# A change to a kernel

A Trainium2 kernel in raw Bass. Each change is traced through the code before it is run; then its result is given, and at the end why.

## The inputs

From the reference program:

~~~python
D_MODEL = 1024
BATCH = 1
SEQ = 256
DEPTH = 2
CTX_LEN = 256
GRID_W = 64
RET_HEADS = 4
RET_DK = 128
RET_DV = 128
RET_W = RET_HEADS * RET_DV
RET_CHUNK = 128
NA_HEADS = 8
NA_DH = 64
NA_W = NA_HEADS * NA_DH
NA_WIN_ROWS = 8
NA_WIN_COLS = 16
NA_ROW_BLOCK = 8
GQA_HEADS = 8
GQA_KV_HEADS = 2
GQA_DH = 64
GQA_W = GQA_HEADS * GQA_DH
GQA_KV_W = GQA_KV_HEADS * GQA_DH
Q_BLOCK = 128
ROPE_THETA = 10000.0
EPS = 1e-6
N_BRANCH = 3
IN_SPLITS = (RET_W, RET_W, RET_W, RET_W, NA_W, NA_W, NA_W, NA_W, GQA_W, GQA_KV_W, GQA_KV_W, GQA_W, N_BRANCH * D_MODEL)
IN_COLS = 4 * RET_W + 4 * NA_W + 2 * GQA_W + 2 * GQA_KV_W + N_BRANCH * D_MODEL
N_MIXERS = 2
N_A = (DEPTH + 1) // 2
N_B = DEPTH // 2
D_FF = 2816
LRU_WIDTH = D_MODEL
LRU_HEADS = 16
LRU_HEAD_DIM = LRU_WIDTH // LRU_HEADS
LRU_C = 8.0
CONV_WIDTH = 4
SG_WIDTH = D_MODEL
SG_HEADS = 8
SG_HEAD_DIM = SG_WIDTH // SG_HEADS
CHUNK = 128
NORM_EPS = 1e-6
_drawn_inputs = setup_inputs
def setup_inputs(seed=0):
    out = dict(first_inputs(seed))
    for name, value in second_inputs(seed + 1).items():
        if name != "x":
            out[name + "_2"] = value
    return out
def setup_inputs(seed=0):
    import zlib
    import numpy as np
    out = dict(_drawn_inputs(seed))
    spreads = {}
    factors = {'norm_w': 2.894,
     'ret_gn_w': 5.487,
     'na_rpb': 8.0,
     'q_norm_w': 8.0,
     'k_norm_w': 8.0,
     'rec_gate_a_b_2': 60.81,
     'rec_gate_x_b_2': 32.919,
     'sg_v_norm_2': 3.601}
    for name, (base, spread) in spreads.items():
        noise = np.random.default_rng([zlib.crc32(name.encode()), seed]).standard_normal(out[name].shape)
        drawn = base * np.exp(spread * noise) if base else spread * noise
        out[name] = jnp.asarray(drawn.astype(out[name].dtype))
    for name, factor in factors.items():
        out[name] = (out[name] * factor).astype(out[name].dtype)
    return out
~~~

## The kernel

This version passes the check below. Parts that the changes do not touch are left out, as marked.

~~~python
from contextlib import ExitStack
import numpy as np
import concourse.bass as bass
from concourse import mybir
F32 = mybir.dt.float32
F32R = mybir.dt.float32r
ALU = mybir.AluOpType
ACT = mybir.ActivationFunctionType
AX_X = mybir.AxisListType.X
P = 128
D = 1024
KC = D // P
SEQ = 256
BOTH = 2 * SEQ
DEPTH = 2
GRID_W = 64
# ... lines 17 to 20 left out
DH = 64
# ... lines 22 to 24 left out
EPS = 1e-6
RAW = 6
SPLIT = 3
AHEAD = 2
IN_AT = dict(zip(
    "rq rk rv rg nq nk nv ng gq gk gv gg mg".split(),
    np.cumsum([0, 512, 512, 512, 512, 512, 512, 512, 512, 512, 128, 128, 512]).tolist(),
))
# ... lines 33 to 56 stand in the diff
                out += [("mg", layer, 2 * q), ("mg", layer, 2 * q + 1), ("w_ret_o", layer, q)]
# ... lines 58 to 60 left out
    for layer in range(DEPTH):
# ... lines 62 to 74 left out
NT = len(TILES)
# ... lines 76 to 84 left out
        cols = slice(P * n, P * n + P)
        if kind == "ada":
            out[t] = a["ada_w"][layer][P * which[1]:P * which[1] + P, D * n:D * n + D]
        elif kind in ("gq", "gg"):
            out[t] = column_tile(a["w_in"][layer], IN_AT[kind] + GQA_COLS[n])
        elif kind in IN_AT:
# ... lines 91 to 93 left out
        elif kind in ("w_na_o", "w_ret_o"):
# ... lines 95 to 97 left out
        elif kind in ("ffn_g", "ffn_u"):
# ... lines 99 to 125 left out
def lay_out_params(a):
    rows = {
# ... lines 128 to 136 left out
        "rec_gate_x_b": by_partition(a["rec_gate_x_b_2"].reshape(1, -1)),
# ... lines 138 to 150 stand in the diff
    pos = np.where(((p % DH) < 32)[:, None], (t // GRID_W)[None], (t % GRID_W)[None]).astype(np.float32)
    ang = (pos * freqs[p % 16][:, None]).astype(np.float32)
    sign = np.where(p % 32 < 16, -1.0, 1.0)[:, None]
# ... lines 154 to 162 stand in the diff
    return np.concatenate([rows[n].astype(np.float32) for n, _ in CONSTS], axis=1)
def lay_out_bias(rpb):
    pad = np.pad(rpb, ((0, 0), (0, 0), (0, 0), (GRID_W - 16, GRID_W - 16)))
    shifted = np.stack([pad[..., GRID_W - 1 - q:2 * GRID_W - 1 - q] for q in range(GRID_W)], axis=3)
    by_row = np.stack([shifted[:, :, 5 - r:11 - r] for r in range(2)], axis=2)
# ... lines 168 to 180 stand in the diff
        self.br, self.branch, self.c, self.cols = br, branch, c, cols
        self.dc, self.evac, self.f, self.first_half = dc, evac, f, first_half
        self.g, self.gate, self.h, self.half_n = g, gate, h, half_n
        self.hp, self.j, self.job, self.k = hp, j, job, k
        self.key_at, self.keys, self.layer, self.live = key_at, keys, layer, live
        self.m, self.m_n, self.mixer, self.norm = m, m_n, mixer, norm
        self.o_use, self.outs, self.part, self.s_use = o_use, outs, part, s_use
        self.slot, self.sq, self.src, self.t = slot, sq, src, t
        self.t_use, self.t_uses, self.tile, self.turn = t_use, t_uses, tile, turn
        self.u, self.up, self.what = u, up, what
class Schedule:
    def __init__(self):
        self.steps = []
        self.counts = {}
        self.uses = {}
        self.tile = 0
        self.half = 0
        self.background = []
        self.due = []
        self.section = None
        self.bn = 0
    def count(self, kind):
        n = self.counts.get(kind, 0)
        self.counts[kind] = n + 1
        return n
    def use(self, bank):
        n = self.uses.get(bank, 0)
        self.uses[bank] = n + 1
        return n
    def add(self, kind, **fields):
        step = Step(kind=kind, n=self.count(kind), **fields)
        self.steps.append(step)
        return step
# ... lines 214 to 216 left out
    def fill(self, slots=1):
# ... lines 218 to 223 left out
    def later(self, parts, add_step):
        self.due.append([parts, add_step])
# ... lines 226 to 233 left out
    def product(self, what, src, n, blocks=KC, parts=(3, 3, 2), **fields):
        kind = TILES[self.tile][0]
        assert kind == what, (kind, what, self.tile)
        first_half = blocks < KC and self.half == 0
        job = Step(kind="job", n=self.use("G"), tile=self.tile, src=src, cols=n, blocks=blocks, what=what,
                   first_half=first_half, half_n=self.count("half") if first_half else None, **fields)
        base = 0 if blocks == KC else 4 * self.half
        if base == 0:
            self.split_ahead(self.tile)
        at = 0
# ... lines 244 to 253 left out
def schedule_layer(s, layer, h_norm):
    live = BOTH if layer == 0 else SEQ
    blocks = live // P
    groups = []
    first = {"h": h_norm}
# ... lines 259 to 261 left out
        return s.product(what, n=n, **src())
# ... lines 263 to 265 left out
        job = proj(name, BOTH)
# ... lines 267 to 275 left out
        job = proj(name, live)
# ... lines 277 to 279 left out
        g.slot = g.n % 2
# ... lines 281 to 283 left out
        units = []
# ... lines 285 to 292 left out
        g.units = units
        g.last_unit = units[-1]
        def slot(i):
            def run():
                if i < len(units):
                    u = units[i]
                    u.s_use = s.use("S")
                    s.add("scores", u=u)
                if 0 <= i - 1 < len(units):
                    u = units[i - 1]
                    u.t_use = s.use("T")
                    s.add("turn_probs", u=u)
                if 0 <= i - 2 < len(units):
                    u = units[i - 2]
                    u.o_use = s.use("O")
                    s.add("values", u=u)
            return run
        slots = [slot(i) for i in range(len(units) + 2)]
# ... lines 311 to 315 left out
    def turn_out(g):
        g.out = s.add("turn_out", g=g, m=s.use("M"))
    def retention_units(g):
        def decay():
            g.decay = s.add("decay", g=g)
        def slot(j):
            def run():
                cols = live if j >= 2 else SEQ
                st = s.add("ret_scores", g=g, j=j, cols=cols, s_use=s.use("S"))
                g.last_scores = st
            return run
# ... lines 327 to 333 stand in the diff
        key("nk", g)
        value("nv", g)
        query("nq", g)
        gate("ng", g)
# ... lines 338 to 344 stand in the diff
            ada_tile(s, section, k)
        del ada[:count]
# ... lines 347 to 359 left out
    def merge(branch, q, last_out):
        br = ("na", "ret", "gqa").index(branch)
        mg = []
# ... lines 363 to 368 stand in the diff
            job = s.product(f"w_{branch}_o", n=live, src=f"o_{branch}", blocks=4, norm=None, parts=None,
                            outs=last_out)
            st = s.add("merge", job=job, dc=dc, br=br, gate=mg[i], cols=live,
                       add_n=s.count("add") if br else None, m_n=s.count("m") if br == 2 else None)
            merged["mg"][dc % 2] = st
    na = [g for g in groups if g.branch == "na"]
# ... lines 375 to 379 left out
    def norm_job(name, g, what, n):
# ... lines 381 to 388 stand in the diff
                g.k_rot = rot
            else:
# ... lines 391 to 397 stand in the diff
        norm_job("gq", g, "query", live)
# ... lines 399 to 409 left out
    norm = new_norm(s, live if layer == 0 else SEQ)
    for dc in range(KC):
        job = s.product("w_out", n=live, src="m", norm=None)
# ... lines 413 to 415 left out
        norm.cols = BOTH
    return norm
def ada_tile(s, section, k):
# ... lines 419 to 424 left out
    if k == KC - 1:
# ... lines 426 to 428 left out
        def turn():
            done.m = s.use("M")
# ... lines 431 to 437 stand in the diff
    norm.units.append(st)
# ... lines 439 to 444 left out
    split = norm.how == "ada"
    st = s.add("normed", norm=norm, k=k, f=s.count("f") if split or norm.how == "out" else None,
               h=s.count("h") if split else None, t_use=s.use("T") if norm.how == "out" else None)
    norm.chunks.append(st)
    return st
def build_schedule():
# ... lines 451 to 457 left out
    norm = new_norm(s, BOTH)
# ... lines 459 to 476 stand in the diff
        follow(s, norm, q, [None] * (2 * q) + ups)
    for layer in range(DEPTH):
        norm = schedule_ffn(s, norm, "h", ("mix_norm", layer))
# ... lines 480 to 492 stand in the diff
    ups = []
# ... lines 494 to 499 left out
def schedule_recurrent(s, norm, weight):
# ... lines 501 to 507 stand in the diff
    s.add("rec_gates", c=KC - 1, s_use=s.use("S"))
    for n in range(KC):
        job = s.product("rec_y", n=SEQ, src="h", norm=None)
# ... lines 511 to 526 left out
def schedule_spatial(s, norm, weight):
# ... lines 528 to 530 left out
    def mix(c):
        s.add("sg_mix", c=c, turn=turns[c], s_use=s.use("S"))
    vnorm = new_norm(s, SEQ, "v", ("sg_v_norm", 0))
# ... lines 534 to 547 stand in the diff
# ... lines 548 to 555 left out
    norm = new_norm(s, SEQ, "h", weight)
    ups = []
    for n in range(KC):
        job = s.product(what, n=SEQ, src="mix", norm=None, mixer=mixer)
# ... lines 560 to 567 left out
def block_kernel(nc, weights, params, consts, tokens, rpb, gate_a, gate_x, spatial, spatial_b, out):
# ... lines 569 to 571 left out
    with ctx:
        def sb(name, shape, dt=F32, stack=None):
            return (stack or ctx).enter_context(nc.sbuf_tensor(name, shape, dt))
        def sem(name):
            return ctx.enter_context(nc.semaphore(name))
# ... lines 577 to 586 left out
        ada = sb("ada", [P, DEPTH, 24, 2])
# ... lines 588 to 593 stand in the diff
        lam = sb("lam", [P, 3, KC])
        square = sb("square", [P, 2, BOTH])
# ... lines 596 to 600 left out
        def C_(name):
            at = CONST_AT[name]
            return con[:, at:at + dict(CONSTS)[name]]
# ... lines 604 to 610 left out
        bias = hb("bias", [P, 2, 2, 6 * GRID_W])
# ... lines 612 to 624 left out
        head_rows = k_s
# ... lines 626 to 629 left out
        hb("reserved", [P, 8 * BOTH + 6 * BOTH + 12 * P + BOTH])
        half_tanh, head_sq = scaled[:, 0, :], scaled[:, 1, :]
        merge_tanh = hb("merge_tanh", [P, 2, BOTH])
        ada_rows = merge_tanh[0:4, :, :].rearrange("p a b -> p (a b)")
        work = hb("work", [P, 4, BOTH])
        probs, probs_t = work[:, 0:2, :], work[:, 2:4, :]
        abs_dif = hb("abs_dif", [P, 3 * P])
# ... lines 637 to 640 left out
# ... lines 641 to 646 stand in the diff
# ... lines 647 to 667 left out
        bank = [ctx.enter_context(nc.psum_tensor(f"bank{i}", [P, 512], F32)) for i in range(8)]
        G, S, T, O, M = bank[0:2], bank[2:4], bank[4:6], bank[6], bank[7]
# ... lines 670 to 678 left out
        m_full, m_free = sem("m_full"), sem("m_free")
# ... lines 680 to 686 stand in the diff
# ... lines 687 to 690 left out
# ... lines 691 to 697 stand in the diff
# ... lines 698 to 732 left out
        def rstd_of(norm):
            return scaled[:, 1, 0:SEQ] if norm.how == "v" else rstd[:, 0:norm.cols]
        def g_buf(g, which):
            if which == "q":
                return q_s[:, g.slot, :]
            if g.branch in ("gqa", "gqa_kv"):
                return k_g[:, :] if which == "k" else v_g[:, :, :]
            return k_s[:, g.slot, :] if which == "k" else v_s[:, g.slot, :, :]
# ... lines 741 to 773 left out
        def _(pool):
# ... lines 775 to 799 left out
            def ret_out_step(st):
                nb = st.g.blocks
                pool.wait_ge(bn_step, st.bn_at + 2 * nb + 1)
# ... lines 803 to 809 stand in the diff
# ... lines 810 to 814 left out
            def spatial_weights_step(st):
# ... lines 816 to 821 stand in the diff
                pool.wait_ge(squared, st.n + 1)
                n = st.blocks * st.norm.cols
                if st.add_n:
                    pool.wait_ge(sq_added, st.add_n)
                pool.tensor_tensor(sum_sq[:, 0:n], sum_sq[:, 0:n], square_of(st), ALU.add).then_inc(sq_added, 1)
# ... lines 827 to 833 stand in the diff
# ... lines 834 to 840 left out
            def mixer_parameters(st):
                if st.n % 2:
                    return
                pool.wait_ge(h_lo_ready, st.norm.chunks[KC - 1].h + 1)
                if st.n == 0:
                    pool.memset(gate_w[:, :, :, :], 0.0).then_inc(mix_zero, 1)
                    pool.wait_ge(mix_zero, 1)
                    for i, w in enumerate((gate_a, gate_x)):
                        halves = w.rearrange("(n two) i j -> two i n j", two=2)
                        for j in range(2):
                            at = slice(DH * j, DH * j + DH)
                            pool.dma_start(gate_w[at, i, :, at], halves[j]).then_inc(mix_landed, 16)
                else:
                    pool.dma_start(ws[:, :, :], spatial.rearrange("h p q -> p h q")).then_inc(mix_landed, 16)
                    rows = spatial_b.rearrange("h p -> (h p)").partition_broadcast(P)
                    pool.dma_start(ws_b[:, :, :].rearrange("p h q -> p (h q)"), rows).then_inc(mix_landed, 16)
# ... lines 857 to 860 left out
            def rec_root_step(st):
                pool.wait_ge(root_out, st.n + 1)
# ... lines 863 to 869 stand in the diff
                if st.kind == "scores" and st.u.bias:
# ... lines 871 to 874 left out
        def _(act):
# ... lines 876 to 898 left out
            def ada_rows_step(st):
                u = st.u
                if u.n:
                    act.wait_ge(m_full, last["section"].m + 1)
                last["section"] = u
                for j, use in enumerate(u.t_uses):
                    if j == 0:
                        act.wait_ge(t_full, use + 1)
                    else:
                        act.wait_ge(tile_used, u.tile + 1)
                    nc.scalar.activation(ada_rows[:, 512 * j:512 * j + 512], T[use % 2][0:4, :], ACT.Copy)\
                        .then_inc(t_free[use % 2], 1)
            def split(t, r, t_static=None):
                base = 0 if r is None else r * RAW
                act.wait_ge(raw_landed[t % RAW], 16 * (t // RAW + 1) if r is None else r * 16 + 16 * (t // RAW + 1))
                if t >= SPLIT:
                    act.wait_ge(tile_used, base + (t - SPLIT + 1))
                nc.scalar.activation(w_hi[:, t % SPLIT, :], raw[:, t % RAW, :], ACT.Copy).then_inc(hi_ready, 1)
            def turn_in_step(st):
# ... lines 918 to 920 left out
                nc.scalar.activation(x[:, st.k, :], T[st.t_use % 2][:, :], ACT.Copy).then_inc(t_free[st.t_use % 2], 1)
            def square_step(st):
                act.wait_ge(*residual_ready(st.up, st.k))
                if st.add_n is not None and st.add_n >= 2:
                    act.wait_ge(sq_added, st.add_n - 1)
                c, n = st.norm.cols, st.blocks
# ... lines 927 to 936 stand in the diff
# ... lines 937 to 1013 left out
            def head_evacuate_step(st):
                n = st.cols
                act.wait_ge(*complete(st.job))
                if st.n >= 1:
                    act.wait_ge(rot_done, st.n)
                nc.scalar.activation(head_rows[:, st.n % 2, 0:n], G[st.job.n % 2][:, 0:n], ACT.Copy)\
# ... lines 1020 to 1029 stand in the diff
                    cnt = 0 if r is None else r * 2
                    act.wait_ge(gate_scaled, cnt + (FC * f + i + 1))
                    nc.scalar.activation(silu_g[:, i % 2, :], silu_g[:, i % 2, :], ACT.Silu).then_inc(silu_ready, 1)
                def hid(i, r=None):
                    cnt = 0 if r is None else r * 2
                    act.wait_ge(hid_ready, cnt + (FC * f + i + 1))
                    nc.scalar.activation(hid_hi[:, i % 2, :], hidden[:, i % 2, :], ACT.Copy).then_inc(hid_hi_ready, 1)
                def round_(i, r=None):
# ... lines 1038 to 1041 left out
                    silu(i + 1, r)
# ... lines 1043 to 1049 stand in the diff
                peeled = 2 if t0 + 3 * FC == NT else 0
# ... lines 1051 to 1095 left out
            def sg_turn_step(st):
                act.wait_ge(t_full, st.t_use + 1)
                nc.scalar.activation(sg_vt[:, st.c % 2, :], T[st.t_use % 2][:, 0:SEQ], ACT.Copy)\
# ... lines 1099 to 1109 stand in the diff
            for st in steps:
# ... lines 1111 to 1113 left out
        def _(dve):
# ... lines 1115 to 1140 left out
            def ada_turn_step(st):
# ... lines 1142 to 1146 left out
                dve.tensor_tensor(ada[:, u.layer, KC * u.c:KC * u.c + KC, :],
                                  M[:, 0:2 * KC].rearrange("p (k j) -> p k j", j=2), b, ALU.add).then_inc(m_free, 1)
# ... lines 1149 to 1151 left out
            def ada_scale_step(st):
                at = PARAM_AT["norm_w"] + KC * st.layer
                dve.wait_ge(m_free, ada_m[st.layer])
                for j in range(2):
                    dve.scalar_tensor_tensor(out=ada_a[:, :, j], in0=ada[:, st.layer, KC:2 * KC, j], scalar=1.0,
# ... lines 1157 to 1164 stand in the diff
                dve.wait_ge(h_hi_ready, st.h + 1)
                dve.scalar_tensor_tensor(out=h_lo[:, k, 0:SEQ], in0=x[:, k, 0:SEQ], scalar=norm_weight(st.norm, k),
                                         in1=h_hi[:, k, 0:SEQ].bitcast(F32), op0=ALU.mult, op1=ALU.subtract)\
# ... lines 1168 to 1174 stand in the diff
# ... lines 1175 to 1180 left out
# ... lines 1181 to 1187 stand in the diff
                    if k == 0:
# ... lines 1189 to 1307 left out
            def ret_out_step(st):
# ... lines 1309 to 1316 left out
                dve.tensor_scalar(ret_rs[:, 0:nb], mean_var[:, 0:nb, 1], EPS, None, ALU.add).then_inc(bn_step, 1)
                dve.wait_ge(ret_pow, st.n + 1)
                for b in range(nb):
                    ins = dve.tensor_scalar(out_rows[:, b, :], O[:, P * b:P * b + P],
# ... lines 1321 to 1338 stand in the diff
                dve.wait_ge(m_free, st.m + 1)
                dve.tensor_tensor(dst[:, 0:SEQ], head_rows[:, st.n % 2, 0:SEQ], head_sq[:, 0:SEQ], ALU.add).then_inc(rot_done, 1)
            def ffn_step(st):
# ... lines 1342 to 1370 left out
                    mult(i + 1, r)
# ... lines 1372 to 1378 stand in the diff
                peeled = 2 if t0 + 3 * FC == NT else 0
# ... lines 1380 to 1459 left out
            run = {"split": lambda st: split(st.t), "turn_in": turn_in_step, "ada_turn": ada_turn_step,
                   "ada_scale": ada_scale_step, "rms": rms_step, "normed": normed_step, "value_turn": value_turn_step,
                   "split_x": split_x_step, "rec_y": rec_y_step, "sg_v": sg_v_step, "sg_u": sg_u_step,
# ... lines 1463 to 1469 stand in the diff
                if st.kind in run:
                    run[st.kind](st)
        @block.tensor
        def _(pe):
# ... lines 1474 to 1525 left out
            def ada_turn_step(st):
                u = st.u
                for use in u.t_uses:
                    pe.wait_ge(*t_out(use))
                pe.wait_ge(m_free, u.m)
                for k in range(KC):
                    ins = nc.tensor.matmul(M[:, 2 * k:2 * k + 2], ada_rows[:, P * k:P * k + P], C_("parts")[0:4, :],
                                           start=True, stop=True)
                ins.then_inc(m_full, 1)
            m_waited, mix_waited = [0], [0]
            def m_base(job):
                return 0 if job.tile < TILES.index(("w_out", 1, 0)) else KC
            def turn_in_step(st):
# ... lines 1539 to 1542 left out
                for b in range(4):
# ... lines 1544 to 1557 stand in the diff
                    return
# ... lines 1559 to 1564 left out
            def value_turn_step(st):
                pe.wait_ge(*evacuated(st.evac.job))
                pe.wait_ge(m_free, st.m)
# ... lines 1568 to 1622 left out
            def ret_out_step(st):
                g = st.g
                pe.wait_ge(*s_out(g.last_scores.s_use))
                pe.wait_ge(m_free, g.v_turn.m + 1)
# ... lines 1627 to 1635 left out
# ... lines 1636 to 1645 stand in the diff
            def ffn_step(st):
                f, t0, norm = st.n, st.t, st.norm
                def up(i, which, r=None, first=False):
                    t = t0 + ffn_tile(which, i)
                    base, cnt = (0, 0) if r is None else (r * 6, r * 2)
                    pe.wait_ge(lo_ready, base + (t + 1))
# ... lines 1652 to 1674 left out
                def round_(i, r=None):
                    up(i + 1, "g", r)
# ... lines 1677 to 1684 stand in the diff
                    round_(2, r)
                down(FC - 1, last=True)
            def rec_gates_step(st):
# ... lines 1688 to 1718 left out
            run = {"product": product_step, "ada_tile": ada_tile_step, "ada_turn": ada_turn_step, "turn_in": turn_in_step, "rms": rms_step,
# ... lines 1720 to 1726 stand in the diff
                    run[st.kind](st)
def kernel(**inputs):
# ... lines 1729 to 1744 left out
    args = [nc.dram_tensor(f"in_{n}", v.shape, F32, kind="ExternalInput").ap() for n, v in arrays.items()]
    args.append(nc.dram_tensor("out", (SEQ, D), F32, kind="ExternalOutput").ap())
# ... lines 1747 to 1749 left out
~~~

## The check

Each version is built for the chip and then run in the instruction-level simulator with its race detector on. The run must end, and the outputs must be finite and agree with the reference within bounds. A version can fail by a data race, a semaphore race, a deadlock, NaN or inf, wrong values, a read of memory that it has not written, or a refusal by the build. The simulator fills memory that was never written with NaN and refuses most reads of bytes that still belong to an earlier tile.

## Change 1, to the kernel above

~~~diff
--- before.py
+++ after.py
@@ -33,24 +33,27 @@
 GQA_COLS = [np.r_[DH * c:DH * c + DH, DH * (c + 4):DH * (c + 4) + DH] for c in range(4)]
 ADA_FIRST = [(0, 0), (0, 1)]
 ADA_BESIDE = [(0, 2), (1, 0), (1, 1), (1, 2)]
-ADA_SLOTS = [0] * 4 + [3, 3, 2] * 4
+ADA_SLOTS = [0] * 4 + [1] * 12 + [2] * 10
 def tile_order():
     out = [("ada", layer, section, k) for layer, section in ADA_FIRST for k in range(KC)]
     for layer in range(DEPTH):
         ada = [("ada", *section, k) for section in ADA_BESIDE for k in range(KC)] if layer == 0 else []
-        slots = list(ADA_SLOTS)
+        slots = list(ADA_SLOTS) if layer == 0 else [0] * len(ADA_SLOTS)
+        def beside(tile):
+            count = slots.pop(0)
+            found = [tile] + ada[:count]
+            del ada[:count]
+            return found
         for c in range(4):
             for n, name in enumerate(("nk", "nv", "nq", "ng")):
                 out.append((name, layer, c))
         for h in range(4):
             for n, name in enumerate(("rk", "rv", "rq", "rg")):
-                out.append((name, layer, h))
-                count = slots.pop(0)
-                out += ada[:count]
-                del ada[:count]
+                out += beside((name, layer, h))
         for q in range(4):
-            out += [("mg", layer, KC + 2 * q), ("mg", layer, KC + 2 * q + 1), ("w_na_o", layer, q)]
-        out += [("gk", layer, 0), ("gv", layer, 0)]
+            out += beside(("mg", layer, KC + 2 * q)) + beside(("mg", layer, KC + 2 * q + 1))
+            out.append(("w_na_o", layer, q))
+        out += beside(("gk", layer, 0)) + beside(("gv", layer, 0))
         for c in range(4):
             out += [("gq", layer, c), ("gg", layer, c)]
             for q in {0: [], 1: [0], 2: [1], 3: [2, 3]}[c]:
@@ -138,13 +141,13 @@
         "rec_lambda": by_partition(a["rec_lambda_2"]), "sg_v_norm": by_partition(a["sg_v_norm_2"]),
     }
     return np.ascontiguousarray(np.concatenate([rows[n] for n, _ in PARAMS], axis=1))
-CONSTS = [("ident", P), ("mean_all", P), ("mean_head", P), ("swap", P), ("cos", SEQ), ("sin", SEQ),
-          ("dif", 3 * P), ("window", GRID_W), ("parts", 2)]
+CONSTS = [("ident", P), ("swap", P), ("cos", SEQ), ("sin", SEQ),
+          ("dif", 3 * P), ("window", GRID_W), ("parts", 2), ("ones", 1),
+          ("heads", 2)]
 CONST_AT = dict(zip([n for n, _ in CONSTS], np.cumsum([0] + [w for _, w in CONSTS]).tolist()))
 NCONST = sum(w for _, w in CONSTS)
 def shape_tables():
     p = np.arange(P)
-    head = (p[:, None] // DH == p[None, :] // DH)
     partner = np.where(p % 32 < 16, p + 16, p - 16)
     t = np.arange(SEQ)
     freqs = (np.float32(10000.0) ** (-np.arange(16, dtype=np.float32) / 16)).astype(np.float32)
@@ -154,9 +157,9 @@
     qc, kc = (p % GRID_W)[:, None], np.arange(GRID_W)[None]
     start = np.clip(qc - 8, 0, GRID_W - 16)
     rows = {
-        "ident": np.eye(P), "mean_all": np.full((P, P), 1.0 / D), "mean_head": head / DH,
-        "swap": (p[:, None] == partner[None, :]), "cos": np.cos(ang), "sin": np.sin(ang) * sign,
+        "ident": np.eye(P), "swap": (p[:, None] == partner[None, :]), "cos": np.cos(ang), "sin": np.sin(ang) * sign,
         "dif": np.arange(3 * P)[None] - P - p[:, None],
+        "ones": np.full((P, 1), 1.0 / D), "heads": (p[:, None] // DH == np.arange(2)[None]) / DH,
         "parts": (p[:, None] % 2 == np.arange(2)[None]),
         "window": np.where((kc >= start) & (kc < start + 16), 0.0, -1e30),
     }
@@ -168,13 +171,14 @@
     by_row = by_row.reshape(DEPTH, NA_HEADS // 2, 2, 2, 6, GRID_W, GRID_W)
     return by_row.transpose(0, 1, 3, 5, 2, 4, 6).reshape(DEPTH, NA_HEADS // 2, P, 2, 6 * GRID_W)
 class Step:
-    def __init__(self, kind, n, chunks=None, first=None, last=None, units=None, how=None, up_n=None, add_n=None, at=None, b=None, base=None, before=None, bias=None, blocks=None,
+    def __init__(self, kind, n, rows=None, m_spread=None, spread=None, chunks=None, first=None, last=None, units=None, how=None, up_n=None, add_n=None, at=None, b=None, base=None, before=None, bias=None, blocks=None,
                  bn_at=None, br=None, branch=None, c=None, cols=None, dc=None, evac=None, f=None,
                  first_half=None, g=None, gate=None, h=None, half_n=None, hp=None, j=None, job=None, k=None,
                  key_at=None, keys=None, layer=None, live=None, m=None, m_n=None, mixer=None, norm=None,
                  o_use=None, outs=None, part=None, s_use=None, slot=None, sq=None, src=None, t=None,
                  t_use=None, t_uses=None, tile=None, turn=None, u=None, up=None, what=None):
         self.kind, self.n = kind, n
+        self.rows, self.m_spread, self.spread = rows, m_spread, spread
         self.chunks, self.first, self.last, self.units, self.how, self.up_n = chunks, first, last, units, how, up_n
         self.add_n, self.at, self.b, self.base = add_n, at, b, base
         self.before, self.bias, self.blocks, self.bn_at = before, bias, blocks, bn_at
@@ -327,7 +331,7 @@
         def out():
             g.ret_out = s.add("ret_out", g=g, o_use=s.use("O"), bn_at=s.bn)
             s.bn += 2 * blocks + 1
-        return [decay] + [slot(j) for j in range(4)] + [out, rest, rest, lambda: turn_out(g)]
+        return [decay] + [slot(j) for j in range(4)] + [out, rest, lambda: turn_out(g)]
     for c in range(4):
         g = new_group("na", c)
         g.bias = s.add("bias", g=g)
@@ -338,7 +342,7 @@
         s.drain()
         s.background = softmax_units(g)
     ada = [(section, k) for section in ADA_BESIDE for k in range(KC)] if layer == 0 else []
-    slots = list(ADA_SLOTS)
+    slots = list(ADA_SLOTS) if ada else [0] * len(ADA_SLOTS)
     def ada_tiles():
         count = slots.pop(0)
         for section, k in ada[:count]:
@@ -363,6 +367,8 @@
         for dc in (2 * q, 2 * q + 1):
             job = proj("mg", live)
             mg.append(s.add("merge_gate", job=job, slot=dc % 2, before=merged["mg"][dc % 2], cols=live))
+            if branch == "na":
+                ada_tiles()
         if branch == "gqa":
             s.drain()
         for i, dc in enumerate((2 * q, 2 * q + 1)):
@@ -381,8 +387,12 @@
         job = proj(name, n)
         evac = s.add("head_evacuate", job=job, what=what, g=g, cols=n)
         def norm():
-            st = s.add("head_norm", job=job, what=what, g=g, cols=n, m=s.use("M"), evac=evac)
-            s.later(3, lambda: rotate(st))
+            st = s.add("head_norm", job=job, what=what, g=g, cols=n, m=s.use("M"), evac=evac,
+                       rows=s.count("rows"))
+            s.later(1, lambda: spread(st))
+        def spread(st):
+            st.spread = s.add("head_spread", norm=st, g=g, what=what, cols=n, m=s.use("M"))
+            s.later(1, lambda: rotate(st))
         def rotate(st):
             rot = s.add("rotate", norm=st, g=g, what=what, m=s.use("M"))
             if what == "key":
@@ -391,7 +401,9 @@
                 g.q_rot = rot
         s.later(1, norm)
     norm_job("gk", kv, "key", BOTH)
+    ada_tiles()
     value("gv", kv)
+    ada_tiles()
     for c in range(4):
         g = new_group("gqa", c)
         g.kv = kv
@@ -431,7 +443,11 @@
             s.add("ada_turn", u=done)
         s.later(2, turn)
 def new_norm(s, cols, how=None, weight=None):
-    return Step("norm", s.count("norm"), cols=cols, m=s.use("M"), how=how, layer=weight, units=[], chunks=[])
+    return Step("norm", s.count("norm"), cols=cols, how=how, layer=weight, units=[], chunks=[])
+def rms(s, norm):
+    norm.m, norm.rows = s.use("M"), s.count("rows")
+    s.add("rms", norm=norm)
+    norm.m_spread = s.use("M")
 def square(s, norm, k, chunks, up):
     st = s.add("square", norm=norm, k=k, blocks=chunks, up=up, first=not norm.units,
                add_n=s.count("sq_add") if norm.units else None)
@@ -459,18 +475,18 @@
     for k in range(KC):
         square(s, norm, k, 1, ups[k])
         ada_tile(s, ADA_FIRST[1], k)
-    s.add("rms", norm=norm)
+    rms(s, norm)
     s.turn_due()
     for layer in range(DEPTH):
         if layer:
-            s.add("rms", norm=norm)
+            rms(s, norm)
         norm.how, norm.layer = "ada", layer
         s.add("ada_scale", layer=layer)
         for k in range(KC):
             normed(s, norm, k)
         norm = schedule_layer(s, layer, norm)
     norm.how, norm.layer = "residual", ("final_norm_w", 0)
-    s.add("rms", norm=norm)
+    rms(s, norm)
     before, norm = norm, new_norm(s, SEQ, "h", ("ffn1_norm", 0))
     for q in range(KC // 2):
         ups = [normed(s, before, k) for k in (2 * q, 2 * q + 1)]
@@ -480,13 +496,15 @@
         mixer = schedule_recurrent if layer == 0 else schedule_spatial
         norm = mixer(s, norm, ("ffn2_norm", layer))
         norm = schedule_ffn(s, norm, *((("h", ("ffn1_norm", 1))) if layer == 0 else ("out", ("final_norm", 0))))
-    s.add("rms", norm=norm)
+    rms(s, norm)
     for k in range(KC):
         normed(s, norm, k)
     s.add("store")
     assert s.tile == NT
     return s
 def schedule_ffn(s, norm, how, weight):
+    norm.m, norm.rows = s.use("M"), s.count("rows")
+    norm.m_spread = s.use("M")
     ffn = s.add("ffn", t=s.tile, norm=norm, job=s.uses["G"], s_use=s.uses["S"])
     s.tile += 3 * FC
     after = new_norm(s, SEQ, how, weight)
@@ -501,7 +519,7 @@
     for n in range(KC):
         job = s.product("rec_r", n=SEQ, src="h", norm=norm if n == 0 else None)
         if n == 0:
-            s.add("rms", norm=norm)
+            rms(s, norm)
         s.add("conv", job=job, c=n, norm=norm)
         if n >= 1:
             s.add("rec_gates", c=n - 1, s_use=s.use("S"))
@@ -534,14 +552,14 @@
     for n in range(KC):
         job = s.product("sg_v", n=SEQ, src="h", norm=norm if n == 0 else None)
         if n == 0:
-            s.add("rms", norm=norm)
+            rms(s, norm)
         square(s, vnorm, n, 1, s.add("sg_v", job=job, c=n, norm=norm))
         if n == 4:
             s.add("spatial_weights", t_uses=[s.use("T"), s.use("T")])
     for n in range(KC):
         job = s.product("sg_u", n=SEQ, src="h", norm=None)
         if n == 0:
-            s.add("rms", norm=vnorm)
+            rms(s, vnorm)
         s.add("sg_u", job=job, c=n)
         normed(s, vnorm, n)
         if n >= 1:
@@ -588,6 +606,7 @@
         ada_a = sb("ada_a", [P, KC, 2])
         eps = sb("eps", [P, 1])
         neg_half = sb("neg_half", [P, 1])
+        stats = sb("stats", [P, 2, 8])
         log_g = sb("log_g", [P, 3, 16])
         gn_half = sb("gn_half", [P, 8])
         q_norm = sb("q_norm", [P, 2])
@@ -641,6 +660,7 @@
         hybrid.close()
         branch_sum = square
         sum_sq = scaled[:, 0, :]
+        row_mean, row_rstd = stats[:, 0, :], stats[:, 1, :]
         silu_g = sb("silu_g", [P, 2, SEQ])
         hidden = sb("hidden", [P, 2, SEQ])
         hid_hi = sb("hid_hi", [P, 2, SEQ], F32R)
@@ -680,7 +700,7 @@
         par_landed, con_landed, tok_landed = sem("par_landed"), sem("con_landed"), sem("tok_landed")
         set_up_dve, set_up_act, set_up_pool = sem("set_up_dve"), sem("set_up_act"), sem("set_up_pool")
         squared, sq_added = sem("squared"), sem("sq_added")
-        rstd_ready = sem("rstd_ready")
+        mean_rows, rstd_rows = sem("mean_rows"), sem("rstd_rows")
         f_ready, shifted, h_hi_ready, h_lo_ready = sem("f_ready"), sem("shifted"), sem("h_hi_ready"), sem("h_lo_ready")
         renormed, a_ready = sem("renormed"), sem("a_ready")
         bias_landed, bias_ready = [sem("bias_landed0"), sem("bias_landed1")], sem("bias_ready")
@@ -691,7 +711,7 @@
         decay_cut = sem("decay_cut")
         bn_step, ret_pow = sem("bn_step"), sem("ret_pow")
         o_hi_ready, o_lo_ready = sem("o_hi_ready"), sem("o_lo_ready")
-        head_rstd, qk_normed, cos_ready, rot_done = sem("head_rstd"), sem("qk_normed"), sem("cos_ready"), sem("rot_done")
+        cos_ready, rot_done = sem("cos_ready"), sem("rot_done")
         added = sem("added")
         m_hi_ready, m_lo_ready = sem("m_hi_ready"), sem("m_lo_ready")
         residual_half = sem("residual_half")
@@ -803,7 +823,7 @@
                 half = neg_half[:, 0:1].to_broadcast([P, nb])
                 pool.tensor_tensor(ret_rs[:, 0:nb], ret_rs[:, 0:nb], half, ALU.pow).then_inc(ret_pow, 1)
             def rotate_step(st):
-                pool.wait_ge(qk_normed, st.n + 1)
+                pool.wait_ge(m_free, st.norm.spread.m + 1)
                 dst = g_buf(st.g, "k" if st.what == "key" else "q")
                 pool.tensor_tensor(head_rows[:, st.n % 2, 0:SEQ], dst[:, 0:SEQ], C_("cos"), ALU.mult).then_inc(cos_ready, 1)
             def merge_step(st):
@@ -816,6 +836,14 @@
                 pool.wait_ge(mix_landed, 6 * 16)
                 pool.affine_select(out=ws[:, :, :], in_=ws[:, :, :], compare_op=ALU.is_ge, fill=0.0, base=0,
                                    pattern=[[0, KC], [-1, P]], channel_multiplier=1).then_inc(ws_cut, 1)
+            def row_rstd_of(rows, n):
+                pool.wait_ge(mean_rows, rows + 1)
+                pool.tensor_tensor(row_rstd[:, 0:n], row_mean[:, 0:n], neg_half[:, 0:1].to_broadcast([P, n]), ALU.pow)\
+                    .then_inc(rstd_rows, 1)
+            def rms_step(st):
+                row_rstd_of(st.norm.rows, st.norm.cols // P)
+            def head_norm_step(st):
+                row_rstd_of(st.rows, 2 * st.cols // P)
             def square_step(st):
                 if st.first:
                     return
@@ -827,7 +855,8 @@
             def ffn_step(st):
                 mixer_parameters(st)
                 f = st.n
-                pool.wait_ge(rstd_ready, st.norm.n + 1)
+                row_rstd_of(st.norm.rows, SEQ // P)
+                pool.wait_ge(m_free, st.norm.m_spread + 1)
                 def scale_silu(i, r=None):
                     cnt = 0 if r is None else r * 2
                     pool.wait_ge(silu_ready, cnt + (FC * f + i + 1))
@@ -863,7 +892,7 @@
                 pool.wait_ge(gated_ready, st.n + 1)
                 v = g_x[:, st.c, :]
                 pool.tensor_tensor(v, v, th[:, st.c, :], ALU.mult).then_inc(bx_ready, 1)
-            run = {"square": square_step, "bias": bias_step, "decay": decay_step, "ret_out": ret_out_step,
+            run = {"square": square_step, "rms": rms_step, "head_norm": head_norm_step, "bias": bias_step, "decay": decay_step, "ret_out": ret_out_step,
                    "rotate": rotate_step, "merge": merge_step, "spatial_weights": spatial_weights_step,
                    "ffn": ffn_step, "rec_gates": rec_gates_step, "rec_root": rec_root_step}
             for st in steps:
@@ -927,10 +956,6 @@
                 src = sg_v[:, st.k:st.k + n, :] if st.norm.how == "v" else x[:, st.k:st.k + n, 0:c]
                 nc.scalar.activation(square_of(st).rearrange("p (a b) -> p a b", a=n), src, ACT.Square)\
                     .then_inc(squared, 1)
-            def rms_step(st):
-                norm = st.norm
-                act.wait_ge(m_full, norm.m + 1)
-                nc.scalar.activation(rstd_of(norm), M[:, 0:norm.cols], ACT.Sqrt, bias=eps[:, 0:1]).then_inc(m_free, 1)
             def split_x_step(st):
                 act.wait_ge(*residual_ready(st.up, st.k))
                 nc.scalar.activation(h_hi[:, st.k, 0:SEQ], x[:, st.k, 0:SEQ], ACT.Copy, scale=norm_weight(st.norm, st.k))\
@@ -1020,10 +1045,6 @@
                     .then_inc(head_copied, 1)
                 nc.scalar.activation(head_sq[:, 0:n], G[st.job.n % 2][:, 0:n], ACT.Square)\
                     .then_inc(g_free[st.job.n % 2], 1)
-            def head_norm_step(st):
-                n = st.cols
-                act.wait_ge(m_full, st.m + 1)
-                nc.scalar.activation(head_sq[:, 0:n], M[:, 0:n], ACT.Sqrt, bias=eps[:, 0:1]).then_inc(m_free, 1)
             def ffn_step(st):
                 f, t0 = st.n, st.t
                 def silu(i, r=None):
@@ -1043,7 +1064,6 @@
                     if r is not None or a + 4 < NT:
                         split(a + 4, r)
                 split(t0 + 2, None)
-                rms_step(st)
                 split(t0 + 3, None)
                 silu(0)
                 round_(0)
@@ -1099,11 +1119,11 @@
                     .then_inc(t_free[st.t_use % 2], 1)
             def sg_mix_step(st):
                 mix_split(st.c, KC + st.n)
-            run = {"split": split_step, "ada_rows": ada_rows_step, "turn_in": turn_in_step, "square": square_step, "rms": rms_step,
+            run = {"split": split_step, "ada_rows": ada_rows_step, "turn_in": turn_in_step, "square": square_step,
                    "normed": normed_step, "evacuate": evacuate_step, "value_rows": value_rows_step,
                    "gate": gate_step, "merge_gate": merge_gate_step, "merge": merge_step, "scores": scores_step,
                    "turn_probs": turn_probs_step, "turn_out": turn_out_step, "decay": decay_step,
-                   "head_evacuate": head_evacuate_step, "head_norm": head_norm_step, "ffn": ffn_step,
+                   "head_evacuate": head_evacuate_step, "ffn": ffn_step,
                    "rec_gates": rec_gates_step, "split_x": split_x_step, "rec_decay": rec_decay_step, "rec_root": rec_root_step,
                    "rec_out": rec_out_step, "sg_v": sg_v_step, "sg_u": sg_u_step, "sg_turn": sg_turn_step,
                    "sg_mix": sg_mix_step}
@@ -1157,8 +1177,14 @@
                                              in1=par[:, at:at + KC], op0=ALU.add, op1=ALU.mult).then_inc(a_ready, 1)
             def rms_step(st):
                 norm = st.norm
-                dve.wait_ge(m_free, norm.m + 1)
-                dve.reciprocal(rstd_of(norm), rstd_of(norm)).then_inc(rstd_ready, 1)
+                mean_rows_of(norm.m, norm.rows, norm.cols // P)
+                dve.wait_ge(m_full, norm.m_spread + 1)
+                dve.tensor_copy(rstd_of(norm), M[:, 0:norm.cols]).then_inc(m_free, 1)
+            def mean_rows_of(m, rows, n):
+                dve.wait_ge(m_full, m + 1)
+                if rows:
+                    dve.wait_ge(rstd_rows, rows)
+                dve.tensor_scalar(row_mean[:, 0:n], M[:, 0:n], EPS, None, ALU.add).then_inc(mean_rows, 1)
             def split_x_step(st):
                 k = st.k
                 dve.wait_ge(*residual_ready(st.up, k))
@@ -1168,7 +1194,7 @@
                     .then_inc(h_lo_ready, 1)
             def scaled_product(st, dst, norm=None):
                 if norm is not None:
-                    dve.wait_ge(rstd_ready, norm.n + 1)
+                    dve.wait_ge(m_free, norm.m_spread + 1)
                 dve.wait_ge(*complete(st.job))
                 dve.tensor_tensor(dst, G[st.job.n % 2][:, 0:SEQ], rstd[:, 0:SEQ], ALU.mult)\
                     .then_inc(g_free[st.job.n % 2], 1)
@@ -1181,7 +1207,7 @@
             def normed_step(st):
                 norm, k, c = st.norm, st.k, st.norm.cols
                 if k == 0:
-                    dve.wait_ge(rstd_ready, norm.n + 1)
+                    dve.wait_ge(m_free, norm.m_spread + 1)
                 if st.h is not None and k >= 2:
                     dve.wait_ge(h_lo_ready, st.h - 1)
                 if norm.how == "ada":
@@ -1321,18 +1347,18 @@
                                             mean_var[:, b, 0:1], ret_rs[:, b:b + 1], ALU.subtract, ALU.mult)
                 ins.then_inc(o_free, 1)
             def head_norm_step(st):
-                n = st.cols
-                dve.wait_ge(m_free, st.m + 1)
-                dve.reciprocal(head_sq[:, 0:n], head_sq[:, 0:n]).then_inc(head_rstd, 1)
-            def rotate_step(st):
-                n, norm = st.norm.cols, st.norm
+                mean_rows_of(st.m, st.rows, 2 * st.cols // P)
+            def head_spread_step(st):
+                n, norm = st.cols, st.norm
                 dst = g_buf(st.g, "k" if st.what == "key" else "q")
                 at = PARAM_AT["k_norm_w"] + st.g.layer
                 w = par[:, at:at + 1] if st.what == "key" else q_norm[:, st.g.layer:st.g.layer + 1]
-                dve.wait_ge(head_rstd, norm.n + 1)
+                dve.wait_ge(m_full, st.m + 1)
                 dve.wait_ge(head_copied, norm.n + 1)
-                dve.scalar_tensor_tensor(out=dst[:, 0:n], in0=head_rows[:, norm.n % 2, 0:n], scalar=w, in1=head_sq[:, 0:n],
-                                         op0=ALU.mult, op1=ALU.mult).then_inc(qk_normed, 1)
+                dve.scalar_tensor_tensor(out=dst[:, 0:n], in0=head_rows[:, norm.n % 2, 0:n], scalar=w, in1=M[:, 0:n],
+                                         op0=ALU.mult, op1=ALU.mult).then_inc(m_free, 1)
+            def rotate_step(st):
+                dst = g_buf(st.g, "k" if st.what == "key" else "q")
                 dve.wait_ge(m_full, st.m + 1)
                 dve.tensor_tensor(head_sq[:, 0:SEQ], M[:, 0:SEQ], C_("sin"), ALU.mult).then_inc(m_free, 1)
                 dve.wait_ge(cos_ready, st.n + 1)
@@ -1372,7 +1398,7 @@
                 split(t0 + 2)
                 rms_step(st)
                 split(t0 + 3)
-                dve.wait_ge(rstd_ready, st.norm.n + 1)
+                dve.wait_ge(m_free, st.norm.m_spread + 1)
                 gate(0)
                 mult(0)
                 round_(0)
@@ -1463,7 +1489,7 @@
                    "ffn_residual": ffn_residual_step, "gate": gate_step, "merge": merge_step, "gated_residual": gated_residual_step,
                    "plain_residual": plain_residual_step, "scores": scores_step, "turn_probs": turn_probs_step,
                    "values": values_step, "turn_out": turn_out_step, "ret_scores": ret_scores_step,
-                   "ret_out": ret_out_step, "head_norm": head_norm_step, "rotate": rotate_step, "ffn": ffn_step,
+                   "ret_out": ret_out_step, "head_norm": head_norm_step, "head_spread": head_spread_step, "rotate": rotate_step, "ffn": ffn_step,
                    "conv": conv_step_dve, "rec_decay": rec_decay_step, "rec_scan": rec_scan_step,
                    "rec_out": rec_out_step, "spatial_weights": spatial_weights_step, "sg_mix": sg_mix_step}
             for st in steps:
@@ -1544,14 +1570,24 @@
                     ins = nc.tensor.transpose(T[st.t_use % 2][:, P * b:P * b + P], tok[:, b, P * st.k:P * st.k + P], ident)
                 ins.then_inc(t_full, 1)
             def rms_step(st):
-                norm = st.norm
-                c, units = norm.cols, norm.units
-                pe.wait_ge(sq_added, units[-1].add_n + 1)
+                norm_mean(st.norm)
+                norm_spread(st.norm)
+            def norm_mean(norm):
+                c, halves = norm.cols, norm.units[0].blocks
+                pe.wait_ge(sq_added, norm.units[-1].add_n + 1)
                 if norm.m:
                     pe.wait_ge(m_free, norm.m)
-                for j in range(units[0].blocks):
-                    ins = nc.tensor.matmul(M[:, 0:c], C_("mean_all"), sum_sq[:, c * j:c * j + c], start=(j == 0),
-                                           stop=(j == units[0].blocks - 1))
+                for b in range(c // P):
+                    for j in range(halves):
+                        ins = nc.tensor.matmul(M[:, b:b + 1], sum_sq[:, c * j + P * b:c * j + P * b + P], C_("ones"),
+                                               start=(j == 0), stop=(j == halves - 1))
+                ins.then_inc(m_full, 1)
+            def norm_spread(norm):
+                pe.wait_ge(rstd_rows, norm.rows + 1)
+                pe.wait_ge(m_free, norm.m_spread)
+                for b in range(norm.cols // P):
+                    ins = nc.tensor.matmul(M[:, P * b:P * b + P], row_rstd[:, b:b + 1].to_broadcast([P, P]), ident,
+                                           start=True, stop=True)
                 ins.then_inc(m_full, 1)
             def normed_step(st):
                 if st.norm.how != "out":
@@ -1636,10 +1672,19 @@
             def head_norm_step(st):
                 pe.wait_ge(*evacuated(st.job))
                 pe.wait_ge(m_free, st.m)
-                nc.tensor.matmul(M[:, 0:st.cols], C_("mean_head"), head_sq[:, 0:st.cols], start=True, stop=True)\
-                    .then_inc(m_full, 1)
+                for b in range(st.cols // P):
+                    ins = nc.tensor.matmul(M[:, 2 * b:2 * b + 2], head_sq[:, P * b:P * b + P], C_("heads"), start=True,
+                                           stop=True)
+                ins.then_inc(m_full, 1)
+            def head_spread_step(st):
+                pe.wait_ge(rstd_rows, st.norm.rows + 1)
+                pe.wait_ge(m_free, st.m)
+                for b in range(st.cols // P):
+                    w = row_rstd[:, 2 * b:2 * b + 2].unsqueeze(2).to_broadcast([P, 2, DH])
+                    ins = nc.tensor.matmul(M[:, P * b:P * b + P], w, ident, start=True, stop=True)
+                ins.then_inc(m_full, 1)
             def rotate_step(st):
-                pe.wait_ge(qk_normed, st.n + 1)
+                pe.wait_ge(m_free, st.norm.spread.m + 1)
                 pe.wait_ge(m_free, st.m)
                 dst = g_buf(st.g, "k" if st.what == "key" else "q")
                 nc.tensor.matmul(M[:, 0:SEQ], C_("swap"), dst[:, 0:SEQ], start=True, stop=True).then_inc(m_full, 1)
@@ -1677,8 +1722,9 @@
                     up(i + 1, "u", r)
                     down(i, r)
                 up(0, "g", first=True)
-                rms_step(st)
+                norm_mean(norm)
                 up(0, "u")
+                norm_spread(norm)
                 round_(0)
                 with pe.Fori(0, (FC - 2) // 2) as r:
                     round_(1, r)
@@ -1720,7 +1766,7 @@
                    "normed": normed_step, "value_turn": value_turn_step, "scores": scores_step,
                    "turn_probs": turn_probs_step, "values": values_step, "turn_out": turn_out_step,
                    "ret_scores": ret_scores_step, "ret_out": ret_out_step, "head_norm": head_norm_step,
-                   "rotate": rotate_step, "ffn": ffn_step, "rec_gates": rec_gates_step,
+                   "head_spread": head_spread_step, "rotate": rotate_step, "ffn": ffn_step, "rec_gates": rec_gates_step,
                    "spatial_weights": spatial_weights_step, "sg_turn": sg_turn_step, "sg_mix": sg_mix_step}
             for st in steps:
                 if st.kind in run:
~~~

### Trace

1. The diff in order.
 - `ADA_SLOTS`: 16 entries become 26. `tile_order` moves part of the beside-ada tiles behind "mg", "gk" and "gv".
 - `CONSTS`: "mean_all" and "mean_head" go; "ones" (1 column) and "heads" (2 columns) arrive.
 - `Step`: new fields `rows`, `m_spread`, `spread`.
 - Retention unit list: one `rest` fewer. `schedule_layer`: `slots` guarded, `ada_tiles()` called after each na `merge_gate`, after gk and after gv.
 - `head_norm` splits into `head_norm` and `head_spread`. `new_norm` no longer takes an M use; `rms()` takes two.
 - SBUF: `stats` [P,2,8], seen as `row_mean` and `row_rstd`.
 - Semaphores: `mean_rows` and `rstd_rows` replace `rstd_ready`, `head_rstd` and `qk_normed`.
 - Pool: pow of `row_rstd`. ACT: the Sqrt steps go. DVE: the reciprocals go; M is read through add EPS, a copy and the head product. PE: narrow mean matmuls and spread matmuls into M.

2. Does the tile order match the schedule? Slots sum to 0·4 + 1·12 + 2·10 = 32 = 4 sections × KC 8. `tile_order` pops 16 times in retention, 8 times at mg, twice at gk/gv, 26 in all. The schedule pops at the 8 na merge gates and at gk and gv; the 16 retention pops lie in left-out lines that the change does not touch. In layer 1 `ada` is empty and all counts are zero. Both sides place the pair of ada tiles after each mg and before `w_na_o`. Consistent.

3. Is the mean arithmetic right? For token block b, `matmul(M[:, b:b + 1], sum_sq[...P columns], C_("ones"))` gives row t = the sum over partitions of sum_sq[:, t] / 1024. Blocks b run one after another, each with j = 0 start and j = halves−1 last. The Trainium skill's PSUM page says a starting matmul clears the has_written bits of the bank and not its data; column b is already complete when b+1 starts, so the clear loses nothing. With c = 512, four columns are written. Heads: 2 columns per block, at most 8, which fits `stats`.

4. Is the spread right? lhsT is `row_rstd[:, b]` broadcast to P columns and rhs is `ident`: out[i, t] = the sum over k of rstd[k]·ident[k, t] = rstd[t]. The head form gives output rows 0..63 column 2b and rows 64..127 column 2b+1, matching "heads". pow by `neg_half` on mean + EPS replaces sqrt and reciprocal. Values hold, and both operands come from SBUF.

5. Can `row_mean` or `row_rstd` be overwritten early? DVE waits `rstd_rows >= rows` before writing `row_mean`, so Pool has read the previous one. Pool waits `mean_rows >= rows + 1`, which follows `m_full` of the new mean; PE issues that after the previous spread when steps keep their order, and matmuls complete in program order. gk norm, spread and rotate are each queued one slot apart, so the next norm follows a product later. Closed.

6. Does M keep one owner? The mean is freed by the DVE add (`m_free` = m+1); the spread waits `m_free, norm.m_spread` = m+1 in `rms()` and in ffn, where the two uses are adjacent. The rms copy, head product and rotate each increment `m_free` once, as does each use. In ffn, PE needs `up(0, "u")` between mean and spread, while DVE has split through t0+2 before `rms_step`; no cycle in the printed lines.

7. Removed waits: rotate formerly waited `qk_normed`. It now waits `m_free, spread.m + 1`, which the DVE product writing `dst` increments. Pool then writes `head_rows` after that product has read it. In ffn, Pool waits for `m_spread + 1` before using rstd. These hold.

8. What does a beside-ada section touch when it completes? `ada_rows_step` on ACT writes `ada_rows[:, 512 * j:512 * j + 512]` for j = 0, 1. The declaration is `ada_rows = merge_tanh[0:4, :, :].rearrange("p a b -> p (a b)")`: 1024 columns, both slots of `merge_tanh`, partitions 0 to 3. Before the change all 32 ada tiles were consumed in the 16 retention slots, ahead of every merge gate, so the alias had disjoint lifetimes.

9. Where do sections end now? Retention supplies 12 tiles: (0,2) ends at tile 8, and (1,0) has k = 0..3. na q = 0, dc = 0: `merge_gate` slot 0, then k = 4, 5. dc = 1: `merge_gate` slot 1, then k = 6, 7, and `k == KC - 1` ends the section. Only afterwards do the two `w_na_o` products and their merges come. Middle trip: (1,1) takes its eight tiles in q = 1 and q = 2's start would begin (1,2); counting 4 per q, (1,1) spans q = 1 and q = 2, ending after dc = 5's gate. (1,2) spans q = 3 (4 tiles) and gk/gv (4 tiles), ending after gv.

10. Does anything hold the row write back from the pending merges? The waits printed in `ada_rows_step` are `m_full` of the previous section, `t_full` for j = 0 and `tile_used` for j = 1. None concerns a merge. Gate slots 0 and 1 are live, because `merge` takes `gate=mg[i]` only after `w_na_o`. The bodies of `merge_gate_step` and of the merge are left out, but the `[P, 2, BOTH]` buffer name and `slot=dc % 2`, `before=merged[...]` fit exactly two slots of `merge_tanh`.

11. Could the merge be ordered after the row write by another path? The merge's product needs the split of `w_na_o`, done AHEAD = 2 tiles early, at k = 6, before the last ada tile's rows. Its G bank was freed by earlier gates. So the merge engine can read `merge_tanh` after ACT has copied T into partitions 0 to 3. No reader-before-writer edge is visible. If the copy lands first, four partitions hold modulation rows in place of tanh, so values are also wrong.

12. The return direction: PE reads `ada_rows` at `ada_turn`, delayed by `s.later(2, turn)`. Later gates on ACT write the same bytes, with no printed wait on that section's `m_full` in the gate path visible; product completion may order some of them.

13. Weighing: the statistics rewrite closes. The moved ada sections write a live alias of the merge gates at q = 0 and again at q = 2, with no wait for the merge reads. The race detector should report that before output comparison; wrong values would be the consequence otherwise. The forecast is a data race on `merge_tanh`/`ada_rows`.

Verdict before the run: it fails with a data race (chance of passing: 12 in 100).

### Result

The version was refused by the build.

~~~text
AssertionError: matmul: the stationary operand (lhsT) lowers to [[16, 128], [1, 2], [0, 64]], which must be a [K, M] pattern with exactly one free dimension (got 3 dims including the partition dim); slice or rearrange lhsT so its free dims merge (the compiler back end: "RHS AP can only have one free dimension")
  line 1793, in kernel: block_kernel(nc, *args)
  line 1498, in block_kernel: @block.tensor
  line 1773, in _: run[st.kind](st)
  line 1684, in head_spread_step: ins = nc.tensor.matmul(M[:, P * b:P * b + P], w, ident, start=True, stop=True)
~~~

## Trying a fix

The message says that the stationary operand of the matmul in `head_spread_step` lowers to `[[16, 128], [1, 2], [0, 64]]`. The pair `[16, 128]` is the partition step over `stats`, 2 x 8 floats wide. `[1, 2]` picks two heads and `[0, 64]` repeats each DH times. Steps 1 and 0 cannot merge, so two free dimensions remain where one is allowed. The change's `unsqueeze(2).to_broadcast([P, 2, DH])` brings this about. `norm_spread` broadcasts one column and keeps one free dimension. A repair must supply each head's column repeated 64 times in memory. `head_sq` is free once the mean matmul has read it, and 64 values for each of 2 * cols / P columns fill exactly cols columns. Pool can write its power there already spread, which needs no space and no output split over partitions.

~~~diff
--- before.py
+++ after.py
@@ -844,5 +844,9 @@
                 row_rstd_of(st.norm.rows, st.norm.cols // P)
             def head_norm_step(st):
-                row_rstd_of(st.rows, 2 * st.cols // P)
+                n = 2 * st.cols // P
+                pool.wait_ge(mean_rows, st.rows + 1)
+                pool.tensor_tensor(head_sq[:, 0:DH * n].rearrange("p (n d) -> p n d", d=DH),
+                                   row_mean[:, 0:n].unsqueeze(2).to_broadcast([P, n, DH]),
+                                   neg_half[:, 0:1].unsqueeze(2).to_broadcast([P, n, DH]), ALU.pow).then_inc(rstd_rows, 1)
             def square_step(st):
                 if st.first:
@@ -1681,6 +1685,6 @@
                 pe.wait_ge(m_free, st.m)
                 for b in range(st.cols // P):
-                    w = row_rstd[:, 2 * b:2 * b + 2].unsqueeze(2).to_broadcast([P, 2, DH])
-                    ins = nc.tensor.matmul(M[:, P * b:P * b + P], w, ident, start=True, stop=True)
+                    ins = nc.tensor.matmul(M[:, P * b:P * b + P], head_sq[:, P * b:P * b + P], ident, start=True,
+                                           stop=True)
                 ins.then_inc(m_full, 1)
             def rotate_step(st):
~~~

The stationary operand becomes a contiguous run of 128 columns. Pool writes `head_sq` after `mean_rows`, which follows the mean matmul's read; PE reads it after `rstd_rows`, and the rotate's write follows that product. The counts stay the same. A three-dimensional power on Pool is a small new risk. The larger one was hidden by the refusal: `ada_rows` lies over `merge_tanh`, whose gates are now live when a section ends, so a race or wrong values is likely. Chance of passing: 24 in 100.

The patched version deadlocked.

~~~text
DeadlockException: Deadlock detected!
simulate(): machine quiescent with 34 timeline(s) still parked — deadlock:
  core 0 I-16554: parked on SemWait { wait: SyncWait { sync_type: semaphore, id: 107, ant_name: Some("lo_ready"), wait_mode: sem_ge_reg, wait_value: None, wait_reg: Some("SP_tmp_65") }, receive_overhead_ns: 0 }
  core 0 I-172: parked on SemWait { wait: SyncWait { sync_type: semaphore, id: 141, ant_name: Some("biased"), wait_mode: sem_ge_imm, wait_value: Some(4), wait_reg: None }, receive_overhead_ns: 8 }
  core 0 I-3381: parked on SemWait { wait: SyncWait { sync_type: semaphore, id: 120, ant_name: Some("m_full"), wait_mode: sem_ge_imm, wait_value: Some(3), wait_reg: None }, receive_overhead_ns: 7 }
  core 0 I-3383: parked on DeviceAcquire { device: Engine { engine: DVE, component: WAIT_STAGE }, role: OTHER, parts: DeviceParts { mask: 65535, mode: 0 } }
[cut]
~~~

### A second try, on top of the first

The first fault is gone; one that it hid now shows. DVE waits for `m_full` 3. The first section's turn is likely M use 0, so the first mean is use 1 and its spread use 2. The spread waits for `m_free` 2, but `mean_rows_of` increments only `mean_rows`: the mean's use is never freed, against step 6. The wait for `biased` 4 is likely Pool, running ahead; the list is cut. Each mean must raise `m_free`, and Pool can wait for that count, so `mean_rows` goes. All three callers, rms, head and ffn, are mended. The patch also closes the overlap of steps 9 and 10, which likely comes next: beside sections put their rows in `bias`, idle once the neighbourhood scores are over; the first two sections keep `merge_tanh`.

~~~diff
--- before.py
+++ after.py
@@ -651,4 +651,7 @@
         merge_tanh = hb("merge_tanh", [P, 2, BOTH])
         ada_rows = merge_tanh[0:4, :, :].rearrange("p a b -> p (a b)")
+        beside_rows = bias[0:4, :, :, :].rearrange("p a b c -> p (a b c)")
+        def rows_of(u):
+            return ada_rows if (u.layer, u.c) in ADA_FIRST else beside_rows
         work = hb("work", [P, 4, BOTH])
         probs, probs_t = work[:, 0:2, :], work[:, 2:4, :]
@@ -701,5 +704,5 @@
         set_up_dve, set_up_act, set_up_pool = sem("set_up_dve"), sem("set_up_act"), sem("set_up_pool")
         squared, sq_added = sem("squared"), sem("sq_added")
-        mean_rows, rstd_rows = sem("mean_rows"), sem("rstd_rows")
+        rstd_rows = sem("rstd_rows")
         f_ready, shifted, h_hi_ready, h_lo_ready = sem("f_ready"), sem("shifted"), sem("h_hi_ready"), sem("h_lo_ready")
         renormed, a_ready = sem("renormed"), sem("a_ready")
@@ -837,13 +840,13 @@
                 pool.affine_select(out=ws[:, :, :], in_=ws[:, :, :], compare_op=ALU.is_ge, fill=0.0, base=0,
                                    pattern=[[0, KC], [-1, P]], channel_multiplier=1).then_inc(ws_cut, 1)
-            def row_rstd_of(rows, n):
-                pool.wait_ge(mean_rows, rows + 1)
+            def row_rstd_of(m, n):
+                pool.wait_ge(m_free, m + 1)
                 pool.tensor_tensor(row_rstd[:, 0:n], row_mean[:, 0:n], neg_half[:, 0:1].to_broadcast([P, n]), ALU.pow)\
                     .then_inc(rstd_rows, 1)
             def rms_step(st):
-                row_rstd_of(st.norm.rows, st.norm.cols // P)
+                row_rstd_of(st.norm.m, st.norm.cols // P)
             def head_norm_step(st):
                 n = 2 * st.cols // P
-                pool.wait_ge(mean_rows, st.rows + 1)
+                pool.wait_ge(m_free, st.m + 1)
                 pool.tensor_tensor(head_sq[:, 0:DH * n].rearrange("p (n d) -> p n d", d=DH),
                                    row_mean[:, 0:n].unsqueeze(2).to_broadcast([P, n, DH]),
@@ -860,5 +863,5 @@
                 mixer_parameters(st)
                 f = st.n
-                row_rstd_of(st.norm.rows, SEQ // P)
+                row_rstd_of(st.norm.m, SEQ // P)
                 pool.wait_ge(m_free, st.norm.m_spread + 1)
                 def scale_silu(i, r=None):
@@ -940,5 +943,5 @@
                     else:
                         act.wait_ge(tile_used, u.tile + 1)
-                    nc.scalar.activation(ada_rows[:, 512 * j:512 * j + 512], T[use % 2][0:4, :], ACT.Copy)\
+                    nc.scalar.activation(rows_of(u)[:, 512 * j:512 * j + 512], T[use % 2][0:4, :], ACT.Copy)\
                         .then_inc(t_free[use % 2], 1)
             def split(t, r, t_static=None):
@@ -1189,5 +1192,5 @@
                 if rows:
                     dve.wait_ge(rstd_rows, rows)
-                dve.tensor_scalar(row_mean[:, 0:n], M[:, 0:n], EPS, None, ALU.add).then_inc(mean_rows, 1)
+                dve.tensor_scalar(row_mean[:, 0:n], M[:, 0:n], EPS, None, ALU.add).then_inc(m_free, 1)
             def split_x_step(st):
                 k = st.k
@@ -1560,5 +1563,5 @@
                 pe.wait_ge(m_free, u.m)
                 for k in range(KC):
-                    ins = nc.tensor.matmul(M[:, 2 * k:2 * k + 2], ada_rows[:, P * k:P * k + P], C_("parts")[0:4, :],
+                    ins = nc.tensor.matmul(M[:, 2 * k:2 * k + 2], rows_of(u)[:, P * k:P * k + P], C_("parts")[0:4, :],
                                            start=True, stop=True)
                 ins.then_inc(m_full, 1)
~~~

Every M use now raises `m_free` once, so the spread's wait can be met, and Pool's wait for the same count follows the write of `row_mean`. Four slices of 384 hold the 1024 row values. The next layer's bias load comes after Pool's rotates, which wait for M uses later than the last section's turn. The risks are left-out lines: how `bias` is read and loaded, and any count still built on the old M uses. Chance of passing: 60 in 100.

The patched version passed the check.

The runs confirm that both faults are gone: the refusal after the first try, the missing `m_free` increment after the second. The patch cures both; the patched version was not run on a chip. No run tested the `bias` hunks alone, and that part guesses at left-out lines, so the overlap is not proven a race. Given up is the narrow head power: Pool writes cols values instead of 2 * cols / P. The first try's sentence that a repair "must supply each head's column repeated 64 times in memory" is too strict: a matmul per head, with one column broadcast to DH as lhsT, also has one free dimension.

## Why change 1 failed

The deciding rule, one free dimension for lhsT, comes from the message. Two free dimensions with counts above one, as here, can merge only if the outer step equals inner step times inner count, and a zero inner step under a nonzero outer one fails that. Before the change, `C_("mean_head")` was a plain slice of 128 columns.

The second rule is a count: every M use that PE waits behind has to raise `m_free` once. The old `rms_step` and `head_norm_step` on ACT did so with the `Sqrt` that read M.

On a chip. The build refuses this version, so no program exists and nothing reaches a chip.

The trace in hindsight. Step 4 went wrong: it checked the values and "both operands come from SBUF", but not the lowered shape of `w`. The printed `.unsqueeze(2).to_broadcast([P, 2, DH])` shows three dimensions.

Step 6 is false too. It says the mean "is freed by the DVE add", but the line ends `.then_inc(mean_rows, 1)`. The run after the first try deadlocked there. Step 13's "the statistics rewrite closes" is false for both reasons.

Steps 8 to 11 found an exposure that the patched version lacks: the beside sections use rows in `bias`. Whether it was a race here no run shows, since the refusal and then the deadlock came first. Step 9 first gives (1,1) all eight tiles in q = 1; its corrected count, four per q, is right.

To carry over. When a change feeds a broadcast view to a matmul as lhsT, write out its step and count pairs and check that the free ones merge into one. When a bank gains a new use, find the increment of its free semaphore by name.
